# A change to a kernel

A Trainium2 kernel in raw Bass for eight cores. Each change is traced through the code before it is run; then its result is given, and at the end why.

## The inputs

From the reference program:

~~~python
D_MODEL = 1024
BATCH = 1
SEQ = 16384
DEPTH = 1
CHUNK = 64
D_A = D_MODEL
D_B = D_MODEL
GROUP = 64
CONV_A_WIDTH = 31
CONV_B_WIDTH = 3
D_FF = 4 * D_MODEL
N_ADA = 6
D_IN = 2 * D_A + 3 * D_B + 2 * D_MODEL
LN_EPS = 1e-5
DEEPNORM_ALPHA = (2.0 * DEPTH) ** 0.25
DEEPNORM_BETA = (8.0 * DEPTH) ** -0.25
kernel_name = "hybrid_conformer_shortconv_gated_block"
def setup_inputs(seed: int = 0) -> dict:
    key = jax.random.key(seed)
    ks = jax.random.split(key, 24)
    f32 = jnp.float32
    L, D = DEPTH, D_MODEL
    def nrm(k, shape, scale):
        return jax.random.normal(k, shape, f32) * scale
    return {
        "x": nrm(ks[0], (BATCH, SEQ, D), 1.0),
        "c": nrm(ks[1], (BATCH, D), 1.0),
        "w_ada": nrm(ks[2], (L, D, N_ADA * D), 0.2 * D ** -0.5),
        "b_ada": nrm(ks[3], (L, N_ADA * D), 0.02),
        "w_in": nrm(ks[4], (L, D, D_IN), D ** -0.5),
        "b_in": nrm(ks[5], (L, D_IN), 0.02),
        "conv_a_w": nrm(ks[6], (L, CONV_A_WIDTH, D_A), CONV_A_WIDTH ** -0.5),
        "conv_a_b": nrm(ks[7], (L, D_A), 0.02),
        "ln_a_g": 1.0 + nrm(ks[8], (L, D_A), 0.02),
        "ln_a_b": nrm(ks[9], (L, D_A), 0.02),
        "w_a_out": nrm(ks[10], (L, D_A, D), D_A ** -0.5),
        "b_a_out": nrm(ks[11], (L, D), 0.02),
        "conv_b_w": nrm(ks[12], (L, CONV_B_WIDTH, D_B), CONV_B_WIDTH ** -0.5),
        "w_b_out": nrm(ks[13], (L, D_B, D), D_B ** -0.5),
        "w_o": nrm(ks[14], (L, D, D), DEEPNORM_BETA * D ** -0.5),
        "b_o": nrm(ks[15], (L, D), 0.02),
        "ln1_g": 1.0 + nrm(ks[16], (L, D), 0.02),
        "ln1_b": nrm(ks[17], (L, D), 0.02),
        "w_up": nrm(ks[18], (L, D, D_FF), D ** -0.5),
        "b_up": nrm(ks[19], (L, D_FF), 0.02),
        "w_down": nrm(ks[20], (L, D_FF, D), DEEPNORM_BETA * D_FF ** -0.5),
        "b_down": nrm(ks[21], (L, D), 0.02),
        "ln2_g": 1.0 + nrm(ks[22], (L, D), 0.02),
        "ln2_b": nrm(ks[23], (L, D), 0.02),
    }
~~~

## The kernel

This version passes the check below. Parts that the changes do not touch are left out, as marked.

~~~python
import numpy as np
import concourse.bass as bass
import concourse.mybir as mybir
from concourse.bass_utils import run_bass_kernel_spmd
F32 = mybir.dt.float32
BF16 = mybir.dt.bfloat16
AF = mybir.ActivationFunctionType
ALU = mybir.AluOpType
NCORES = 8
D = 1024
KC = 8
SEQ = 16384
TPC = SEQ // NCORES
NB = 2
TB = TPC // NB
NS = TB // 512
NT = TB // 128
HALO = 32
R = 8
NPH = TB // R
HC = HALO // R
PW = NPH + HC
TW = R * PW
# ... lines 24 to 29 stand in the diff
LN_AT = [11, 8]
NORM_AT = [{**{("x", 12 + i): [i] for i in range(12)}, **{("g", i): [12 + i] for i in range(4)}},
           {**{("x", 9 + i): [2 * i, 2 * i + 1] for i in range(7)}, ("g", 0): [14], ("g", 1): [15]}]
SILU_AT = [{**{("x", 14 + i): [i] for i in range(10)}, **{("g", i): [10 + i] for i in range(6)}},
           {**{("x", 10 + i): [2 * i, 2 * i + 1] for i in range(6)}, **{("g", i): [12 + i] for i in range(4)}}]
DFF = 4096
FC = DFF // 128
ALPHA = float(2.0 ** 0.25)
# ... lines 38 to 48 left out
    def step(self, key, by=1):
        self.n += by
        self.book[self.name, key] = self.n
        return self.h, by
    def at(self, key):
        return self.h, (1 if self.told is None else self.told[self.name, key])
class Line:
# ... lines 56 to 58 left out
    def wait_ge(self, sem, val):
        k = str(sem)
        if self.past.get(k, 0) < val:
            self.eng.wait_ge(sem, val)
            self.past[k] = val
def build_program(told=None):
    nc = bass.Bass("TRN2", target_bir_lowering=False)
    pe, act, dve, pool, sp = nc.tensor, nc.scalar, nc.vector, nc.gpsimd, nc.sync
    P, A, V, G, S = Line(pe), Line(act), Line(dve), Line(pool), Line(sp)
    book = {}
    def sem(name):
        return Sem(nc, name, book, told)
    def din(name, shape):
        return nc.dram_tensor(name, shape, F32, kind="ExternalInput").ap()
    xs = din("xs", [TPC + HALO, D])
# ... lines 74 to 76 left out
    bg_d = din("bg", [128, 2048])
    bc_d = din("bc", [128, 6144])
    w_ada = din("w_ada", [D, 6 * D])
    w_in = din("w_in", [D, 7 * D])
    w_a_out = din("w_a_out", [D, D])
    w_b_out = din("w_b_out", [D, D])
    w_o = din("w_o", [D, D])
    w_up = din("w_up", [D, DFF])
    w_down = din("w_down", [DFF, D])
    y = nc.dram_tensor("y", [TPC, D], F32, kind="ExternalOutput").ap()
    x1d = nc.dram_tensor("x1d", [TPC, D], F32, kind="Internal").ap()
# ... lines 88 to 91 left out
    HSZ = TW * KC * 2
    OFF_H = [A0, A0 + HSZ]
# ... lines 94 to 96 left out
    OFF_CB = A0 + 5 * HSZ
    OFF_WT = OFF_CB + 32768
    OFF_TMP = OFF_WT + 10240
    OFF_TQ = OFF_TMP + 16384
# ... lines 101 to 103 left out
    def sb(off, shape, dtype, name):
        made[0] += 1
        return nc.alloc_sbuf_tensor_at("%s_%d" % (name, made[0]), list(shape), dtype, offset=lo + off).ap()
# ... lines 107 to 115 left out
    bob = sb(o, [128, D], BF16, "bob"); o += 2048
    bdb = sb(o, [128, D], BF16, "bdb"); o += 2048
    g1b = sb(o, [128, D], F32, "g1b"); o += 4096
    g2b = sb(o, [128, D], F32, "g2b"); o += 4096
# ... lines 120 to 136 left out
    sums = sb(OFF_TQ + 2304, [128, 2, 128], F32, "sums")
    ssum = sb(OFF_TQ + 3328, [128, NPH], F32, "ssum")
    halo = [sb(OFF_TQ + 1280 + i * 512, [128, KC, R, HC], BF16, "halo") for i in range(2)]
    bank = [nc.alloc_psum_tensor("bank%d" % i, [128, 512], F32).ap() for i in range(8)]
    wb = [sb(W0 + i * 8192, [128, 8, 512], BF16, "wb") for i in range(NWB)]
    wlast = [sb(o_, [128, 8, 512], BF16, "wlast") for o_ in (OFF_WT, OFF_TMP + 4096)]
    identf = sb(OFF_TMP, [128, 128], F32, "identf")
    cst_f = sb(OFF_TMP + 1024, [128, 160], F32, "cstf")
# ... lines 145 to 152 stand in the diff
          [sb(OFF_CB + i * 4096, [128, D], F32, "xt") for i in range(6)]]
    xn = [[sb(OFF_WT + i * 2048, [128, D], BF16, "xn") for i in range(5)],
          [sb(OFF_CB + 24576 + i * 2048, [128, D], BF16, "xn") for i in range(3)]]
    u = [sb(OFF_U, [128, KC, TW], BF16, "u") for b in range(NB)]
    ur = [sb(OFF_UR, [128, 4, R, 2, PW], BF16, "ur") for b in range(NB)]
    sg = [sb(OFF_TMP + i * 2048, [128, 512], F32, "sg") for i in range(3)]
    cbuf = [sb(OFF_CB, [128, 4, 2 * R, NPH], F32, "cbuf") for b in range(NB)]
    wt2 = [sb(OFF_WT + i * 5120, [128, 4, LAGS, 128], BF16, "wt") for i in range(2)]
    cbf = [sb(OFF_TMP + 6144 + i * 1024, [128, 512], BF16, "cbf") for i in range(4)]
    csq = [sb(OFF_TMP + 10240 + i * 1024, [128, 512], BF16, "csq") for i in range(4)]
    mean = sb(OFF_TMP + 14336, [128, NPH], F32, "mean")
    rstd = sb(OFF_TMP + 14848, [128, NPH], F32, "rstd")
    msq = sb(OFF_TMP + 15360, [128, NPH], F32, "msq")
    u2 = [sb(OFF_UR, [128, KC, TB], BF16, "u2") for b in range(NB)]
    nb = [sb(o_, [128, 2 * R, NPH], BF16, "nb") for o_ in [OFF_TMP + 6144, OFF_TMP + 10240, OFF_WT, OFF_WT + 4096]]
    p = [sb(off, [128, KC, TW], BF16, "p") for off in (OFF_P, OFF_H[0])]
# ... lines 169 to 175 stand in the diff
    NX = [4, 5]
    h2n = [[sb(o_, [128, D], BF16, "h2n") for o_ in [OFF_WT + 8192, OFF_CACT]],
           [sb(o_, [128, D], BF16, "h2n") for o_ in [OFF_TMP + 12288, OFF_TMP + 14336]]]
    h2T = [sb(OFF_H[b], [128, KC, TB], BF16, "h2T") for b in range(NB)]
    fT = sb(OFF_P, [128, FC, TB], BF16, "fT")
    rr = [sb(o_, [128, 512], BF16, "rr") for o_ in [OFF_WT + 8192, OFF_WT + 9216, OFF_TAB, OFF_TAB + 1024]]
    x1r = [sb(o_, [128, D], F32, "x1r") for o_ in [OFF_H[0] + i * 4096 for i in range(4)] + [OFF_CB + 16384 + i * 4096 for i in range(4)]]
    gt = [sb(OFF_TMP + i * 2048, [128, 512], F32, "gt") for i in range(2)]
# ... lines 184 to 192 left out
        return xs[HALO + b * TB:HALO + (b + 1) * TB].rearrange("(n r) d -> r n d", r=R)[t]
    def halfcols(b, kc, s):
        return phases(hT[b][:, kc, :])[:, 4 * s:4 * s + 4, HC:PW]
    def pcols(b, t, j, c):
        r0, r1 = CH[b][c]
        return t[:, j, r0 * PW:r1 * PW] if b == 0 else phases(t[:, j, :])[:, r0:r1, HC:PW]
    def pview(b, ap, c):
        r0, r1 = CH[b][c]
        return ap[:, 0:(r1 - r0) * PW] if b == 0 else ap[:, 0:(r1 - r0) * NPH].rearrange("p (r n) -> p r n", n=NPH)
    def pwidth(b, c):
        return (CH[b][c][1] - CH[b][c][0]) * (PW if b == 0 else NPH)
# ... lines 204 to 209 stand in the diff
    d_ur = [[sem("d_ur%d_%d" % (jb, c)) for c in range(3)] for jb in range(4)]
    d_u2 = [sem("d_u2_%d" % jb) for jb in range(4)]
    d_wo = [sem("d_wo%d" % h) for h in range(2)]
    d_wl = [sem("d_wl%d" % i) for i in range(2)]
    d_xr = [sem("d_xr%d" % i) for i in range(5)]
    d_x1s = [sem("d_x1s%d" % i) for i in range(5)]
    d_x1r = [sem("d_x1r%d" % t) for t in range(NT)]
    d_y = [sem("d_y%d" % t) for t in range(NT)]
    d_yh = [sem("d_yh%d" % h) for h in range(2)]
    p_tr, p_ada, p_gate, p_val = sem("p_tr"), sem("p_ada"), sem("p_gate"), sem("p_val")
    p_cv, p_st, p_gb, p_cb = sem("p_cv"), sem("p_st"), sem("p_gb"), sem("p_cb")
    p_mg, p_mv, p_pj, p_up, p_dn, p_dw = sem("p_mg"), sem("p_mv"), sem("p_pj"), sem("p_up"), sem("p_dn"), sem("p_dw")
    a_c, a_sd, a_h, a_mo, a_sg, a_cq, a_rs, a_nb, a_hn, a_rr = (sem(n) for n in (
        "a_c", "a_sd", "a_h", "a_mo", "a_sg", "a_cq", "a_rs", "a_nb", "a_hn", "a_rr"))
    v_k, v_bs, v_st, v_rc, v_xn, v_h, v_mod, v_mo, v_pr, v_hl, v_wt, v_cb, v_ln, v_nm, v_dg = (sem(n) for n in (
        "v_k", "v_bs", "v_st", "v_rc", "v_xn", "v_h", "v_mod", "v_mo", "v_pr", "v_hl", "v_wt", "v_cb", "v_ln", "v_nm", "v_dg"))
    v_sg, v_v, v_tb, v_mg, v_x1, v_af, v_l1, v_f, v_gt, v_xr, v_y, v_g, v_wo = (sem(n) for n in (
        "v_sg", "v_v", "v_tb", "v_mg", "v_x1", "v_af", "v_l1", "v_f", "v_gt", "v_xr", "v_y", "v_g", "v_wo"))
    g_id, g_bias, g_x, g_xb = sem("g_id"), sem("g_bias"), sem("g_x"), sem("g_xb")
    WG, WX, WGB, WM, WU, WD = [0, 18], [4, 22], [8, 26], [10, 28], [36, 50], [44, 58]
    def wev(i, part=0):
        whole = not (i < 2 or 10 <= i < 18 or 28 <= i < 36)
        return (d_wa if whole or part == 0 else d_wb)[i % NWB].at(i)
# ... lines 233 to 247 left out
    def pe_program():
        def trans(key, src, n, ready, prev):
# ... lines 250 to 258 left out
            i.then_inc(*p_tr.step(key))
# ... lines 260 to 263 left out
        def cols(nts, one):
# ... lines 265 to 267 left out
            for i_, nt in enumerate(nts):
                P.wait_ge(*d_ada[nt if nt < 4 else 4 + nt % 2].at(nt))
                for j in range(4):
                    c_ = i_ * 4 + j
                    for kc in range(KC):
                        i = pe.matmul(bank[bi][:, c_:c_ + 1], wada[nt][:, kc, j * 128:(j + 1) * 128], cact[:, kc:kc + 1],
                                      start=(kc == 0), stop=(kc == KC - 1))
            i.then_inc(*p_ada.step(nts))
        def gate(nt):
            bi, was = take(("ada", nt), (v_g, nt))
# ... lines 278 to 284 stand in the diff
        def pair(kind, b, j, c, wa, wv):
            jj = j % 4
            key = (kind, b, j, c)
            P.wait_ge(*wev(wa, jj // 2))
            for e in hT_ready(b, CH[b][c][1]):
                P.wait_ge(*e)
            bi, was = take(key + ("g",), (a_sg, key))
            if was:
# ... lines 293 to 301 left out
        def stats(b, m):
# ... lines 303 to 306 left out
            for k, src in enumerate((cbf[2 * m % 4], csq[2 * m % 4], cbf[(2 * m + 1) % 4], csq[(2 * m + 1) % 4])):
                i = pe.matmul(bank[6][32 * k:32 * k + 32, :], smask, src, start=(m == 0), stop=(m == 7))
            i.then_inc(*p_st.step((b, m)))
        def spread(b):
            P.wait_ge(*v_ln.at((b, "sum")))
            P.wait_ge(*d_sums.at(0))
# ... lines 313 to 328 left out
        def gb(b, j, s, wg):
# ... lines 330 to 345 left out
            for n_, (k3, o0, o1, r0, dn) in enumerate(seq):
# ... lines 347 to 349 left out
        def branch(b, br, g, idx, w):
# ... lines 351 to 355 left out
            mm8(grp4(bank[bi]), lambda kc: wb[w % NWB][:, kc, jj * 128:(jj + 1) * 128], lambda kc: halfcols(b, kc, s), p_mg.step(key))
# ... lines 357 to 360 left out
            for kc in range(KC):
                if br == 0:
                    P.wait_ge(*v_v.at((b, kc, s)))
                else:
                    P.wait_ge(*d_u2[kc // 2].at(b))
# ... lines 366 to 371 left out
                P.wait_ge(*was[0].at(was[1]))
                P.wait_ge(*v_wo.at((h, 3)))
                P.wait_ge(*v_mg.at((b, 7, t // 4)))
                mm8(bank[bi], lambda kc: mg[b][:, kc, t * 128:(t + 1) * 128], lambda kc: wo[h][:, kc, :], p_pj.step((b, t, h)))
        def glu(b):
            n = 0
            for g in range(2):
                wa, wv = WG[b] + 2 * g, WG[b] + 2 * g + 1
# ... lines 380 to 388 stand in the diff
            n = 0
            for g in range(2):
                wx, wc = WX[b] + 2 * g, WX[b] + 2 * g + 1
                for jj in range(4):
                    for c in range(len(CH[b])):
                        pair("p", b, 4 * g + jj, c, wx, wc)
                        for q in CONV_AT[b].get(n, ()):
                            conv(b, q)
                            if q > 2 and q % 2 == 1:
                                stats(b, (q - 3) // 2)
# ... lines 399 to 407 stand in the diff
        def gbs(b):
            for g in range(2):
                for jj in range(4):
# ... lines 411 to 419 stand in the diff
            for g in range(4):
                wB, wA = WM[b] + 2 * g, WM[b] + 2 * g + 1
                for br, idx in ((0, 0), (0, 1), (1, 0), (0, 2), (1, 1), (0, 3), (1, 2), (1, 3)):
                    branch(b, br, g, idx, wB if br == 0 else wA)
                    for t in range(NT):
                        gq, i_ = divmod(t, 3)
                        if b == 0 and n == 9 * gq + 8 + 2 * i_:
# ... lines 427 to 438 left out
        def up(b):
            n = 0
            for g in range(8):
                w = WU[b] + g
                for jj in range(4):
                    for s in range(NS):
# ... lines 445 to 458 left out
        def down(b):
# ... lines 460 to 469 left out
            for gq in range(4):
                w = WD[b] + gq
                for t in range(NT):
                    if gq == 0:
                        if t < 6:
                            P.wait_ge(*held[t][0].at(held[t][1]))
                        elif b == 0:
# ... lines 477 to 483 left out
                    elif t == NT - 1:
# ... lines 485 to 510 left out
    def gb_by_act(j, s):
        return s == 0 or j * NS + s >= 6
# ... lines 513 to 515 left out
    for b_ in range(NB):
        for g_ in range(2):
            for c_ in range(len(CH[b_])):
                for jj_ in range(4):
                    sg_seq["u", b_, 4 * g_ + jj_, c_] = 0
# ... lines 521 to 523 left out
        for j_ in range(8):
            for s_ in range(NS):
                sg_seq["gb", b_, j_, s_] = 0
        for g_ in range(4):
            for br_, idx_ in ((0, 0), (0, 1), (1, 0), (0, 2), (1, 1), (0, 3), (1, 2), (1, 3)):
                sg_seq["m", b_, br_, g_, idx_] = 0
    sg_at = [*sg_seq]
    sg_seq = {k: i for i, k in enumerate(sg_at)}
# ... lines 532 to 541 left out
    def act_program():
        def root(sl, n, eps, key):
            A.wait_ge(*v_st.at(key))
            act.activation(sl[2][:n, :], sl[1][:n, 1:2], AF.Sqrt, bias=eps[:n, :], scale=1.0).then_inc(*a_sd.step(key))
        def evac0(i):
            key = ("h", 0, i)
            A.wait_ge(*p_tr.at(key))
# ... lines 549 to 557 left out
        def evac(kind, b, t, nd):
            key = (kind, b, t)
            sc, sh = (SC1, SH1) if kind == "h" else (SC2, SH2)
            A.wait_ge(*p_tr.at(key))
            A.wait_ge(*v_mod.at((2, 3, 0, 1) if kind == "h" else (8, 9)))
# ... lines 563 to 567 left out
        def modulate(c):
            r0, r1 = CH[0][c]
            A.wait_ge(*v_mod.at((2, 3, 0, 1)))
            A.wait_ge(*v_h.at(("h", 0, r1)))
            A.wait_ge(*a_h.at(("h", 0, r1)))
# ... lines 573 to 576 left out
        def gate(key, src, n, func, col, done):
            A.wait_ge(*done)
            if sg_free(key):
                A.wait_ge(*sg_free(key))
            act.activation(sg_of(key)[:, 0:n], src[:, 0:n], func, bias=pvec[:, PV_BIN + col:PV_BIN + col + 1], scale=1.0).then_inc(*a_sg.step(key))
        def pair(kind, b, j, c):
            key = (kind, b, j, c)
            gate(key, bank[bank_of[key + ("g",)]], pwidth(b, c), AF.Sigmoid if kind == "u" else AF.Identity,
                 (8 if kind == "u" else 32) + j, p_gate.at(key))
        def squares(b, q):
# ... lines 587 to 594 stand in the diff
                A.wait_ge(*v_mg.at((0, 7, 1)))
            A.wait_ge(*v_cb.at((b, q)))
            src = cbuf[b][:, q // 4, (q % 4) * 4:(q % 4) * 4 + 4, :]
            act.activation(grp4(cbf[t]), src, AF.Identity)
            act.activation(grp4(csq[t]), src, AF.Square).then_inc(*a_cq.step((b, q)))
        def silus(b, k):
            jb, hh, part = k // 4, (k // 2) % 2, k % 2
            A.wait_ge(*v_nm.at((b, 2 * jb + hh, 1)))
            if k == 0:
                A.wait_ge(*p_cv.at((b, 15)))
# ... lines 605 to 610 left out
        def norm(b, t):
            k = t % NX[b]
            sl = slB[t % 4]
            A.wait_ge(*v_rc.at(("x0", b, t, "nm")))
            if t > 1:
                A.wait_ge(*p_tr.at(("h2", b, t - 2)))
            elif b == 0 and t == 0:
                A.wait_ge(*d_u2[3].at(1))
                A.wait_ge(*d_u2[2].at(1))
# ... lines 620 to 631 left out
        def xc(b):
            n = 0
            for j in range(8):
                for c in range(len(CH[b])):
# ... lines 636 to 638 left out
                    if n == LN_AT[b]:
                        A.wait_ge(*v_ln.at((b, "var")))
# ... lines 641 to 644 left out
        def gbs(b):
            for j in range(8):
                for s in range(NS):
                    key = ("gb", b, j, s)
                    if gb_by_act(j, s):
                        gate(key, bank[bank_of[key]], 512, AF.Identity, 16 + j, p_gb.at(key))
                    n = j * NS + s
                    for k in SILU_AT[b].get(("g", n), ()):
                        silus(b, k)
        def merge(b):
            n = 0
            for g in range(4):
                for br, idx in ((0, 0), (0, 1), (1, 0), (0, 2), (1, 1), (0, 3), (1, 2), (1, 3)):
                    key = (b, br, g, idx)
                    j = 2 * g + idx // 2
                    gate(("m",) + key, bank[bank_of[("mg",) + key]], 512, AF.Sigmoid, (48 if br == 0 else 40) + j, p_mg.at(key))
# ... lines 661 to 678 left out
        def up(b):
            for n in range(64):
                fc = n // 2
                A.wait_ge(*p_up.at((b, n)))
                if n > 3:
                    A.wait_ge(*v_f.at((b, n - 4)))
                elif b == 0 and n == 0:
                    A.wait_ge(*p_tr.at(("h2", 0, 7)))
                    A.wait_ge(*d_x1s[3].at((0, 7)))
                    A.wait_ge(*a_hn.at((0, 7)))
# ... lines 689 to 693 left out
        A.wait_ge(*d_pvec.at(0))
        act.activation(cact, pvec[:, PV_C:PV_C + 8], AF.Silu).then_inc(*a_c.step(0))
        A.wait_ge(*v_k.at("eps2"))
# ... lines 697 to 711 left out
    def dve_program():
# ... lines 713 to 721 left out
        def recip(sl, n, key, nm=False):
# ... lines 723 to 725 left out
            if nm:
                dve.tensor_scalar(sl[3][:n, :], sl[1][:n, 0:1], sl[2][:n, 0:1], -1.0, ALU.mult, ALU.mult).then_inc(*v_rc.step(key + ("nm",)))
        def xnorm(b, i):
# ... lines 729 to 731 left out
            if i >= m:
                V.wait_ge(*p_tr.at(("h", b, i - m)))
            elif b == 1:
                V.wait_ge(*a_nb.at((0, 15)))
            dve.tensor_scalar(xn[b][i % m][:n, :], xt[b][k][:n, :], sl[1][:n, 0:1], sl[2][:n, 0:1],
                              ALU.subtract, ALU.mult).then_inc(*v_xn.step((b, i)))
# ... lines 738 to 741 left out
        def evac0(i):
            key = ("h", 0, i)
            V.wait_ge(*p_tr.at(key))
# ... lines 745 to 753 left out
        def evac(kind, b, t, nd):
            key = (kind, b, t)
            sc, sh = (SC1, SH1) if kind == "h" else (SC2, SH2)
            V.wait_ge(*p_tr.at(key))
            psb = bank[7].bitcast(BF16).rearrange("p (k t) -> p k t", k=8)
            for kc in range(KC - nd, KC):
                out = hT[1][:, kc, t * PW + HC:(t + 1) * PW] if kind == "h" else h2T[b][:, kc, t * 128:(t + 1) * 128]
                i = dve.tensor_scalar(out, psb[:, kc, :], modT[:, sc + kc:sc + kc + 1], modT[:, sh + kc:sh + kc + 1], ALU.mult, ALU.add)
            i.then_inc(*v_h.step(key))
        def mod(nts, c_, dst, one):
            V.wait_ge(*p_ada.at(nts))
            return dve.scalar_tensor_tensor(modT[:, dst:dst + 8], bank[bank_of["cols", nts]][:, c_:c_ + 8], 1.0 if one else 0.0,
                                            pvec[:, PV_BADA + dst:PV_BADA + dst + 8], ALU.add, ALU.add)
        def gate(nt, gb):
            half = nt % 2
            V.wait_ge(*p_ada.at(nt))
            gh = gb[:, half * 512:(half + 1) * 512]
            dve.scalar_tensor_tensor(gh, bank[bank_of["ada", nt]], 1.0 / ALPHA, gh, ALU.mult, ALU.add).then_inc(*v_g.step(nt))
        def gate_bias(i, gb):
            V.wait_ge(*d_bg[i].at(0))
            dve.tensor_scalar(gb, gb, 1.0, 1.0 / ALPHA, ALU.add, ALU.mult).then_inc(*v_g.step(("bias", i)))
            V.wait_ge(v_g.h, v_g.n)
        def modulate(c):
# ... lines 777 to 779 left out
            for kc in range(5):
                view = hT[0][:, kc, r0 * PW:r1 * PW]
                i = dve.tensor_scalar(view, view, modT[:, SC1 + kc:SC1 + kc + 1], modT[:, SH1 + kc:SH1 + kc + 1], ALU.mult, ALU.add)
            i.then_inc(*v_mo.step(c))
        def pair(kind, b, j, c):
            key = (kind, b, j, c)
            dst = u[b] if kind == "u" else p[b]
# ... lines 787 to 789 left out
            dve.scalar_tensor_tensor(pcols(b, dst, j, c), pview(b, bank[bank_of[key + ("v",)]], c), pvec[:, col:col + 1],
                                     pview(b, sg_of(key), c), ALU.add, ALU.mult).then_inc(*v_pr.step(key + ("s",)))
            if b == 0:
                c0, c1 = CH[0][c][0] * PW, CH[0][c][1] * PW
                hv = phases(dst[:, j, c0:c1])[:, :, 0:HC]
                V.wait_ge(v_pr.h, v_pr.n)
                dve.tensor_scalar(hv, hv, mask_col, None, ALU.mult).then_inc(*v_pr.step(key + ("m",)))
# ... lines 797 to 802 left out
        def build_wt(b, q):
# ... lines 804 to 807 left out
            dve.tensor_tensor(wt2[q % 2].rearrange("p a m (c q) -> p (a m) c q", q=R), tab, msk, ALU.mult).then_inc(*v_wt.step((b, q)))
        def conv(b, q):
            V.wait_ge(*p_cv.at((b, q)))
            dve.tensor_tensor(cbuf[b][:, q // 4, (q % 4) * 4:(q % 4) * 4 + 4, :], grp4(bank[bank_of["cv", b, q]]),
                              pvec[:, PV_CAB + q * 4:PV_CAB + q * 4 + 4].unsqueeze(2).broadcast_to([128, 4, NPH]), ALU.add).then_inc(*v_cb.step((b, q)))
            if q + 2 < 16:
                build_wt(b, q + 2)
        def ln_sums(b):
            V.wait_ge(*p_st.at((b, 7)))
# ... lines 817 to 824 stand in the diff
            V.wait_ge(v_ln.h, v_ln.n)
            dve.scalar_tensor_tensor(rstd, bank[7][:, NPH:2 * NPH], 1.0 / D, msq, ALU.mult, ALU.subtract).then_inc(*v_ln.step((b, "var")))
        def norm_sub(b, i):
            jb, hh, part = i // 4, (i // 2) % 2, i % 2
            v_ = cbuf[b][:, jb, hh * 8:(hh + 1) * 8, :]
            if part:
                V.wait_ge(v_nm.h, v_nm.n)
            dve.tensor_tensor(v_, v_, (rstd if part else mean).unsqueeze(1).broadcast_to([128, 8, NPH]),
                              ALU.mult if part else ALU.subtract).then_inc(*v_nm.step((b, 2 * jb + hh, part)))
        def build_dg3(b, j):
            dve.tensor_tensor(dg3[j % 2], ident.unsqueeze(1).broadcast_to([128, 3, 128]),
                              pvec[:, PV_CBW + j * 3:PV_CBW + j * 3 + 3].unsqueeze(2).broadcast_to([128, 3, 128]), ALU.mult).then_inc(*v_dg.step((b, j)))
        def glu(b):
            if b == 1:
                V.wait_ge(*p_mv.at((0, 0, 3, 3)))
                put_halo(0, u[1])
            n = 0
            for g in range(2):
                for c in range(len(CH[b])):
                    for jj in range(4):
                        pair("u", b, 4 * g + jj, c)
                        if b == 0 and n == 0:
# ... lines 847 to 857 stand in the diff
        def xc(b):
            if b == 0:
                V.wait_ge(*d_wtab.at(0))
                V.wait_ge(*p_tr.at(("h", 0, 8)))
# ... lines 862 to 867 stand in the diff
                for c in range(len(CH[b])):
                    pair("p", b, j, c)
                    for q in CONV_AT[b].get(n, ()):
                        conv(b, q)
                    if n == LN_AT[b]:
                        ln_sums(b)
                        ln_var(b)
                    if n == LN_AT[b] + 1:
                        V.wait_ge(*a_rs.at(b))
                        dve.reciprocal(rstd, rstd).then_inc(*v_ln.step((b, "rstd")))
                        V.wait_ge(v_ln.h, v_ln.n)
                        build_dg3(b, 0)
# ... lines 880 to 888 stand in the diff
                keep_halo(1, p[0])
        def gbs(b):
            for j in range(8):
                for s in range(NS):
                    key = ("gb", b, j, s)
                    n = j * NS + s
                    if not gb_by_act(j, s):
                        V.wait_ge(*p_gb.at(key))
                        col = PV_BIN + 16 + j
                        dve.tensor_scalar(sg_of(key), bank[bank_of[key]], pvec[:, col:col + 1], None, ALU.add).then_inc(*v_sg.step(key))
                        V.wait_ge(v_sg.h, v_sg.n)
                    else:
                        V.wait_ge(*a_sg.at(key))
                    V.wait_ge(*p_cb.at((b, j, s)))
                    dve.tensor_tensor(v[b][:, j, s * 512:(s + 1) * 512], bank[bank_of["cb", b, j, s]], sg_of(key), ALU.mult).then_inc(*v_v.step((b, j, s)))
                    if s == NS - 1 and j + 2 < 8:
# ... lines 905 to 913 stand in the diff
            V.wait_ge(*d_wo[h].at(0))
            part = wo[h][:, 2 * k:2 * k + 2, :]
            dve.tensor_tensor(part, part, g1b[:, h * 512:(h + 1) * 512].unsqueeze(1).broadcast_to([128, 2, 512]), ALU.mult).then_inc(*v_wo.step((h, k)))
        def merge(b):
            n = 0
            for g in range(4):
                for br, idx in ((0, 0), (0, 1), (1, 0), (0, 2), (1, 1), (0, 3), (1, 2), (1, 3)):
# ... lines 921 to 925 left out
                    V.wait_ge(*d_u2[0].at(b))
                    V.wait_ge(*d_u2[1].at(b))
                    if v_mg.n:
                        V.wait_ge(v_mg.h, v_mg.n)
                    if br == 0:
                        dve.tensor_tensor(tb[s], src, sg_of(("m",) + key), ALU.mult).then_inc(*v_tb.step(key))
                    else:
                        dve.scalar_tensor_tensor(tb[2], src, pvec[:, PV_BAO + j:PV_BAO + j + 1], sg_of(("m",) + key),
                                                 ALU.add, ALU.mult).then_inc(*v_tb.step(key))
# ... lines 935 to 947 left out
        def affine(dst, sl, gcol, bcol):
            dve.scalar_tensor_tensor(dst, dst, sl[1][:, 0:1], gcol, ALU.subtract, ALU.mult).then_inc(*v_af.step(v_af.n))
            V.wait_ge(v_af.h, v_af.n)
            return dve.scalar_tensor_tensor(dst, dst, sl[2][:, 0:1], bcol, ALU.mult, ALU.add)
        def p3(b, t, lag, lags):
# ... lines 953 to 961 left out
            if lag == lags[1]:
                recip(slA[t % 4], 128, ("x1", b, t))
                V.wait_ge(*d_bc.at(0))
# ... lines 965 to 971 left out
        def up(b):
            for n in range(64):
# ... lines 974 to 977 left out
                dve.tensor_tensor(fT[:, fc, s * 512:(s + 1) * 512], rr[n % 4], rr[n % 4], ALU.mult).then_inc(*v_f.step((b, n)))
# ... lines 979 to 981 left out
        def down(b):
            def resid(h, t):
                hs = slice(h * 512, (h + 1) * 512)
                V.wait_ge(*p_dn.at((b, h, t)))
                if b == 0 and h == 0 and t == 0:
                    V.wait_ge(*p_tr.at(("h2", 1, 7)))
                    V.wait_ge(*d_x1s[2].at((1, 7)))
                dve.tensor_tensor(gt[t % 2], bank[t], g2b[:, hs], ALU.mult).then_inc(*v_gt.step((b, h, t)))
# ... lines 990 to 997 left out
            def out(t):
                recip(sl5[t], 128, ("y", b, t))
                V.wait_ge(*d_bc.at(1))
# ... lines 1001 to 1026 left out
        V.wait_ge(*d_cst.at(0))
        dve.tensor_copy(cmask, cst_f).then_inc(*v_k.step("cmask"))
        V.wait_ge(*d_pvec.at(0))
# ... lines 1030 to 1033 left out
            glu(b)
            xc(b)
            gbs(b)
            merge(b)
        for b in range(NB):
            up(b)
            down(b)
    def pool_program():
# ... lines 1042 to 1053 stand in the diff
            pool.dma_start(out=wb[i % NWB], in_=wsrc(w, r0, c0)).then_inc(*d_wa[i % NWB].step(i, 16))
        def first_half(i, w, c0):
            if i >= NWB:
                G.wait_ge(*wfree[i - NWB][0].at(wfree[i - NWB][1]))
            pool.dma_start(out=wb[i % NWB][:, :, 0:256], in_=wsrc(w, 0, c0, 256)).then_inc(*d_wa[i % NWB].step(i, 16))
        def other_half(i, w, c0):
            pool.dma_start(out=wb[i % NWB][:, :, 256:512], in_=wsrc(w, 0, c0, 256)).then_inc(*d_wb[i % NWB].step(i, 16))
        def merge_w(b, n):
            i, g = WM[b] + n, n // 2
            first_half(i, w_in, (6144 if n % 2 == 0 else 5120) + g * 256)
            other_half(i, w_b_out if n % 2 == 0 else w_a_out, g * 256)
        def up_w(b, g):
            whole(WU[b] + g, w_up, 0, g * 512)
        def down_w(b, n):
            whole(WD[b] + n, w_down, (n % 4) * 1024, (n // 4) * 512)
        def down_last(b):
            for i in range(2):
                pool.dma_start(out=wlast[i], in_=wsrc(w_down, (2 + i) * 1024, 512)).then_inc(*d_wl[i].step(b, 16))
        def bias(b, t):
            k = t % NX[b]
            G.wait_ge(*d_xr[k].at((b, t)))
            pool.tensor_tensor(x1[b][k], x1[b][k], bob, ALU.add).then_inc(*g_x.step((b, t)))
        def bias_down(b):
            for t in range(NT):
                G.wait_ge(*d_x1r[t].at(b))
                pool.tensor_tensor(x1r[t], x1r[t], bdb, ALU.add).then_inc(*g_xb.step((b, t)))
        def front(b):
            if b == 1:
                whole(WG[1], w_in, 0, 1024)
# ... lines 1083 to 1099 stand in the diff
        pool.affine_select(out=identf, in_=identf, pattern=[[-1, 128]], compare_op=ALU.is_equal,
                           fill=0.0, base=0, channel_multiplier=1).then_inc(*g_id.step(1))
        for nt in (2, 3, 0, 1):
            ada(nt)
        first_half(0, w_in, 1024)
        first_half(1, w_in, 0)
        other_half(0, w_in, 1280)
# ... lines 1107 to 1127 stand in the diff
        merge_w(1, 1)
        G.wait_ge(*a_nb.at((1, 3)))
        pool.dma_start(out=wo[0], in_=wsrc(w_o, 0, 0)).then_inc(*d_wo[0].step(0, 16))
        G.wait_ge(*a_nb.at((1, 7)))
        pool.dma_start(out=wo[1], in_=wsrc(w_o, 0, 512)).then_inc(*d_wo[1].step(0, 16))
        merge_w(1, 2)
        merge_w(1, 3)
        G.wait_ge(*g_bias.at("o"))
        bias(0, 0)
        bias(0, 1)
        merge_w(1, 4)
        bias(0, 2)
        merge_w(1, 5)
        bias(0, 3)
        bias(0, 4)
        merge_w(1, 6)
        bias(0, 5)
        merge_w(1, 7)
# ... lines 1146 to 1165 left out
        G.wait_ge(*a_hn.at((1, 6)))
        G.wait_ge(*d_x1s[3].at((1, 3)))
        G.wait_ge(*d_x1s[4].at((1, 4)))
        G.wait_ge(*d_x1s[0].at((1, 5)))
        G.wait_ge(*d_x1s[1].at((1, 6)))
        down_last(0)
        G.wait_ge(*g_bias.at("d"))
# ... lines 1173 to 1179 left out
        G.wait_ge(*p_dn.at((0, 1, 7)))
# ... lines 1181 to 1184 left out
    def sp_program():
        def load_x(b, i):
# ... lines 1187 to 1189 left out
            sp.dma_start(out=xt[b][k][:n, :], in_=src).then_inc(*d_x[b][k].step(i, 16))
        def relayout(b, jb, c):
            for j in (2 * jb, 2 * jb + 1):
                S.wait_ge(*v_pr.at(("u", b, j, c, "m" if b == 0 else "s")))
            if b == 1:
                S.wait_ge(*v_hl.at(("put", 0)))
            for r in range(*CH[b][c]):
                i = sp.dma_start(out=ur[b][GC * r:GC * (r + 1), jb], in_=u[b][:, 2 * jb:2 * jb + 2, r * PW:(r + 1) * PW])
                i.then_inc(*d_ur[jb][c].step(b, 16))
        def back(b, jb):
            S.wait_ge(*a_nb.at((b, 4 * jb + 3)))
            for q in range(R):
                i = sp.dma_start(out=u2[b][:, 2 * jb:2 * jb + 2, q * NPH:(q + 1) * NPH], in_=nb[jb][q:128:R])
                i.then_inc(*d_u2[jb].step(b, 16))
        def load_x1(b, t):
            k = t % NX[b]
            if t >= NX[b]:
                S.wait_ge(*a_hn.at((b, t - NX[b])))
                S.wait_ge(*d_x1s[k].at((b, t - NX[b])))
            elif b == 0:
                S.wait_ge(*d_u2[(2, 3, 1, 1)[t]].at(1))
                if t == 3:
                    S.wait_ge(*p_cv.at((1, 15)))
            else:
                if t < 2:
                    S.wait_ge(*a_hn.at((0, 4 + t)))
                    S.wait_ge(*d_x1s[t].at((0, 4 + t)))
                else:
                    S.wait_ge(*v_mg.at((1, 7, 1)))
            sp.dma_start(out=x1[b][k], in_=xrows(b, t)).then_inc(*d_xr[k].step((b, t), 16))
        def store_x1(b, t):
            k = t % NX[b]
            S.wait_ge(*v_l1.at((b, t)))
            sp.dma_start(out=drows(x1d, b, t), in_=x1[b][k]).then_inc(*d_x1s[k].step((b, t), 16))
        def down(b):
            for t in (4, 5, 6, 7, 0, 1, 2, 3):
                S.wait_ge(*d_x1s[t % NX[b]].at((b, t)))
                if b == 0:
                    S.wait_ge(*p_pj.at((1, 7, 1)))
                    S.wait_ge(*p_up.at((0, 63)))
                elif t < NT - 1:
                    S.wait_ge(*d_y[t].at(0))
                else:
                    S.wait_ge(*d_yh[0].at(0))
                    S.wait_ge(*d_yh[1].at(0))
                sp.dma_start(out=x1r[t], in_=drows(x1d, b, t)).then_inc(*d_x1r[t].step(b, 16))
            for t in range(NT - 1):
                S.wait_ge(*v_y.at((b, t, 1)))
                sp.dma_start(out=drows(y, b, t), in_=x1r[t]).then_inc(*d_y[t].step(b, 16))
            for h in range(2):
                hs = slice(h * 512, (h + 1) * 512)
                S.wait_ge(*v_y.at((b, NT - 1, h)))
                sp.dma_start(out=drows(y, b, NT - 1)[:, hs], in_=x1r[NT - 1][:, hs]).then_inc(*d_yh[h].step(b, 16))
        sp.dma_start(out=pvec, in_=pvec_d).then_inc(*d_pvec.step(0, 16))
        for i in range(9):
            load_x(0, i)
        sp.dma_start(out=cst_f, in_=cst_d[:, 0:160]).then_inc(*d_cst.step(0, 16))
        sp.dma_start(out=sums.rearrange("p a b -> p (a b)"), in_=cst_d[:, 160:416]).then_inc(*d_sums.step(0, 16))
        for b in range(NB):
            for g in range(2):
# ... lines 1250 to 1258 stand in the diff
                for i in range(4):
# ... lines 1260 to 1275 stand in the diff
            store_x1(0, t)
            load_x1(0, t + 4)
        for t in range(4, 8):
            store_x1(0, t)
        for t in range(5):
            load_x1(1, t)
        for t in range(3):
            store_x1(1, t)
# ... lines 1284 to 1286 left out
        S.wait_ge(*v_l1.at((1, 7)))
        sp.dma_start(out=bc, in_=bc_d[:, 2048:4096]).then_inc(*d_bc.step(1, 16))
        down(0)
        down(1)
        for t in range(NT - 1):
            S.wait_ge(*d_y[t].at(1))
        S.wait_ge(*d_yh[0].at(1))
        S.wait_ge(*d_yh[1].at(1))
# ... lines 1295 to 1301 left out
def kernel(x, c, w_ada, b_ada, w_in, b_in, conv_a_w, conv_a_b, ln_a_g, ln_a_b, w_a_out, b_a_out, conv_b_w, w_b_out,
           w_o, b_o, ln1_g, ln1_b, w_up, b_up, w_down, b_down, ln2_g, ln2_b):
    f = lambda a: np.ascontiguousarray(np.asarray(a, dtype=np.float32))
    x2 = f(x).reshape(SEQ, D)
# ... lines 1306 to 1317 left out
    caw = f(conv_a_w).reshape(31, D)
# ... lines 1319 to 1334 left out
    ba = f(b_ada).reshape(6, D)
    for i, sec in enumerate((0, 1, 3, 4)):
# ... lines 1337 to 1342 left out
    bg = np.ascontiguousarray(np.broadcast_to(np.concatenate([ba[2], ba[5]])[None, :], (128, 2 * D)))
    bcv = np.concatenate([f(v_).reshape(-1) for v_ in (ln1_g, ln1_b, ln2_g, ln2_b, b_o, b_down)])
    bcm = np.ascontiguousarray(np.broadcast_to(bcv[None, :], (128, 6 * D)))
    wts = dict(w_ada=f(w_ada).reshape(D, 6 * D), w_in=f(w_in).reshape(D, 7 * D), w_a_out=f(w_a_out).reshape(D, D),
               w_b_out=f(w_b_out).reshape(D, D), w_o=f(w_o).reshape(D, D), w_up=f(w_up).reshape(D, DFF),
               w_down=f(w_down).reshape(DFF, D))
    in_maps = []
    for k in range(NCORES):
        xsk = np.zeros((TPC + HALO, D), np.float32)
# ... lines 1352 to 1365 left out
    return out.reshape(1, SEQ, D).astype(np.float32)
~~~

## The check

Each version is built for the chip and then run in the instruction-level simulator with its race detector on. The run must end, and the outputs must be finite and agree with the reference within bounds. A version can fail by a data race, a semaphore race, a deadlock, NaN or inf, wrong values, a read of memory that it has not written, or a refusal by the build. The simulator fills memory that was never written with NaN and refuses most reads of bytes that still belong to an earlier tile. The race detector takes semaphore waits and drains, with what follows from them, as order. Queue order serves between TensorE's matmuls and transposes, except in the row-tile case below; on another engine it does not order a compute instruction's write after an earlier compute instruction's read, whatever the distance. It also counts as data races, when nothing orders them, two engines on one PSUM bank and 32-partition quadrant, reads included; two matmuls from different row tiles of one tiling mode into one bank and quadrant; and two Pool instructions in which different Q7 cores both read or both write the same 16 partitions, the cores being counted from each operand's start partition. A wait on an engine's compute instruction covers its earlier compute instructions. Most reads of SBUF or PSUM bytes last written under another tensor's name are refused, padding included.

## Change 1, to the kernel above

~~~diff
--- before.py
+++ after.py
@@ -24,6 +24,7 @@
 GC = 16
 NG = D // GC
 LAGS = 5
+GATE_AT = {8: 4, 10: 5, 12: 10, 14: 11}
 CH = [[(0, 3), (3, 6), (6, 8)], [(0, 4), (4, 8)]]
 CONV_AT = [{n: [q for q in ((3 * n + 1) // 2, (3 * n + 1) // 2 + 1)[:2 - n % 2] if q < 16] for n in range(11)},
            {n: [2 * n, 2 * n + 1] for n in range(8)}]
@@ -145,8 +146,10 @@
     wada = {}
     for nt in range(4):
         wada[nt] = sb(OFF_CB + nt * 8192, [128, 8, 512], BF16, "wada")
-    for nt in range(4, 12):
+    for nt in range(6, 10):
         wada[nt] = sb(OFF_H[1] + (nt % 2) * 8192, [128, 8, 512], BF16, "wada")
+    for i, nt in enumerate((4, 5, 10, 11)):
+        wada[nt] = sb(OFF_CB + i * 8192, [128, 8, 512], BF16, "wada")
     hT = [sb(OFF_H[b], [128, KC, TW], BF16, "hT") for b in range(NB)]
     xt = [[sb(o_, [128, D], F32, "xt") for o_ in
            [OFF_TMP + 12288] + [OFF_P + i * 4096 for i in range(4)] + [OFF_UR + i * 4096 for i in range(4)]],
@@ -169,7 +172,7 @@
     v = [sb(OFF_U, [128, KC, TB], BF16, "v") for b in range(NB)]
     mg = [sb(off, [128, KC, TB], BF16, "merged") for off in (OFF_P, OFF_CB + 16384)]
     tb = [sb(OFF_TMP + 6144 + i * 2048, [128, 512], F32, "tb") for i in range(3)]
-    bst = sb(OFF_TMP + 12288, [128, D], F32, "bstage")
+    bst = [sb(OFF_H[0] + i * 4096, [128, D], F32, "bstage") for i in range(2)]
     wo = [sb(OFF_CB + h * 8192, [128, 8, 512], BF16, "wo") for h in range(2)]
     x1 = [[sb(o_, [128, D], F32, "x") for o_ in [OFF_WT, OFF_WT + 4096, OFF_TMP + 12288, OFF_TAB]],
           [sb(o_, [128, D], F32, "x") for o_ in [OFF_WT, OFF_WT + 4096] + [OFF_TMP + i * 4096 for i in range(3)]]]
@@ -204,6 +207,7 @@
     d_pvec, d_cst, d_sums, d_wtab, d_bc, d_bst = sem("d_pvec"), sem("d_cst"), sem("d_sums"), sem("d_wtab"), sem("d_bc"), sem("d_bst")
     d_bg = [sem("d_bg%d" % i) for i in range(2)]
     d_ada = [sem("d_ada%d" % i) for i in range(4)] + [sem("d_adah%d" % i) for i in range(2)]
+    d_gt = {nt: sem("d_gt%d" % nt) for nt in (4, 5, 10, 11)}
     d_wa = [sem("d_wa%d" % i) for i in range(NWB)]
     d_wb = [sem("d_wb%d" % i) for i in range(NWB)]
     d_x = [[sem("d_x%d_%d" % (b, i)) for i in range(len(xt[b]))] for b in range(NB)]
@@ -278,7 +282,7 @@
             if was:
                 P.wait_ge(*was[0].at(was[1]))
             P.wait_ge(*v_k.at("cactb"))
-            P.wait_ge(*d_ada[4 + nt % 2].at(nt))
+            P.wait_ge(*d_gt[nt].at(0))
             for kc in range(KC):
                 i = pe.matmul(bank[bi], cactb[:, kc, :], wada[nt][:, kc, :], start=(kc == 0), stop=(kc == KC - 1))
             i.then_inc(*p_ada.step(nt))
@@ -380,9 +384,8 @@
                 for c in range(len(CH[b])):
                     for jj in range(4):
                         pair("u", b, 4 * g + jj, c, wa, wv)
-                        if b == 0 and n == 18:
-                            gate(4)
-                            gate(5)
+                        if b == 1 and n in GATE_AT:
+                            gate(GATE_AT[n])
                         n += 1
                 wfree[wa] = wfree[wv] = (p_val, ("u", b, 4 * g + 3, len(CH[b]) - 1))
         def xc(b):
@@ -399,9 +402,9 @@
                         if n == LN_AT[b]:
                             stats(b, 7)
                             spread(b)
-                        if b == 0 and n == 8:
+                        if b == 0 and n == 12:
                             cols((6, 7), False)
-                        if b == 0 and n == 19:
+                        if b == 0 and n == 22:
                             cols((8, 9), True)
                         n += 1
                 wfree[wx] = wfree[wc] = (p_val, ("p", b, 4 * g + 3, len(CH[b]) - 1))
@@ -411,9 +414,6 @@
                     for s in range(NS):
                         j = 4 * g + jj
                         gb(b, j, s, WGB[b] + g)
-                        if b == 0 and j * NS + s == 11:
-                            gate(10)
-                            gate(11)
                 wfree[WGB[b] + g] = (p_gb, ("gb", b, 4 * g + 3, 1))
         def merge(b):
             n = 0
@@ -587,8 +587,6 @@
             t = q % 4
             if q > 3:
                 A.wait_ge(*p_st.at((b, q // 2 - 2)))
-            elif b == 1 and q == 2:
-                A.wait_ge(*g_bias.at("d"))
             elif b == 0 and q == 0:
                 A.wait_ge(*v_k.at("cmask"))
             elif b == 1 and q == 0:
@@ -817,8 +815,6 @@
             dve.tensor_reduce(ssum, grp4(bank[6]).rearrange("p s n -> p n s"), mybir.AxisListType.X, ALU.add).then_inc(*v_ln.step((b, "sum")))
         def ln_var(b):
             V.wait_ge(*p_st.at((b, "spread")))
-            if b == 1:
-                V.wait_ge(*g_bias.at("d"))
             dve.tensor_scalar(mean, bank[7][:, 0:NPH], 1.0 / D, None, ALU.mult).then_inc(*v_ln.step((b, "mean")))
             V.wait_ge(v_ln.h, v_ln.n)
             dve.tensor_tensor(msq, mean, mean, ALU.mult).then_inc(*v_ln.step((b, "msq")))
@@ -847,11 +843,11 @@
                             modulate(1)
                         if b == 0 and n == 4:
                             modulate(2)
-                        if b == 0 and n == 18:
-                            gate_bias(0, g1b)
-                            gate_bias(1, g2b)
-                            gate(4, g1b)
-                            gate(5, g1b)
+                        if b == 1 and n in GATE_AT:
+                            nt = GATE_AT[n]
+                            if nt % 2 == 0:
+                                gate_bias(nt // 10, (g1b, g2b)[nt // 10])
+                            gate(nt, (g1b, g2b)[nt // 10])
                         n += 1
             if b == 0:
                 keep_halo(0, u[0])
@@ -862,6 +858,7 @@
             build_wt(b, 0)
             build_wt(b, 1)
             if b == 1:
+                V.wait_ge(*g_bias.at("d"))
                 put_halo(1, p[1])
             n = 0
             for j in range(8):
@@ -880,9 +877,9 @@
                         build_dg3(b, 1)
                     for i in NORM_AT[b].get(("x", n), ()):
                         norm_sub(b, i)
-                    if b == 0 and n == 8:
+                    if b == 0 and n == 12:
                         mod((6, 7), 0, SH2, False).then_inc(*v_mod.step((6, 7)))
-                    if b == 0 and n == 19:
+                    if b == 0 and n == 22:
                         mod((8, 9), 0, SC2, True).then_inc(*v_mod.step((8, 9)))
                     n += 1
             if b == 0:
@@ -905,9 +902,6 @@
                         build_dg3(b, j + 2)
                     for i in NORM_AT[b].get(("g", n), ()):
                         norm_sub(b, i)
-                    if b == 0 and n == 11:
-                        gate(10, g2b)
-                        gate(11, g2b)
                     if b == 1 and n >= 8:
                         scale_wo((n - 8) // 4, n % 4)
         def scale_wo(h, k):
@@ -1042,12 +1036,19 @@
         def wsrc(w, r0, c0, n=512):
             return w.rearrange("(kc p) c -> p kc c", p=128)[:, r0 // 128:r0 // 128 + 8, c0:c0 + n]
         def ada(nt):
-            if nt in (6, 7):
-                G.wait_ge(*p_ada.at(nt - 2))
-            elif nt >= 8:
-                G.wait_ge(*p_ada.at((6, 7) if nt < 10 else (8, 9)))
+            if nt >= 8:
+                G.wait_ge(*p_ada.at((6, 7)))
             s_ = d_ada[nt if nt < 4 else 4 + nt % 2]
             pool.dma_start(out=wada[nt], in_=wsrc(w_ada, 0, nt * 512)).then_inc(*s_.step(nt, 16))
+        def gates():
+            G.wait_ge(*p_tr.at(("h", 1, 7)))
+            for nt in (4, 5, 10, 11):
+                pool.dma_start(out=wada[nt], in_=wsrc(w_ada, 0, nt * 512)).then_inc(*d_gt[nt].step(0, 16))
+        def biases():
+            for i, (dst, g_, nt) in enumerate(((bob, g1b, 5), (bdb, g2b, 11))):
+                G.wait_ge(*v_g.at(nt))
+                G.wait_ge(*d_bst.at(i))
+                pool.tensor_tensor(dst, bst[i], g_, ALU.mult).then_inc(*g_bias.step("od"[i]))
         def whole(i, w, r0, c0):
             if i >= NWB:
                 G.wait_ge(*wfree[i - NWB][0].at(wfree[i - NWB][1]))
@@ -1083,17 +1084,20 @@
                 whole(WG[1] + 1, w_in, 0, 0)
                 whole(WG[1] + 2, w_in, 0, 1536)
                 whole(WG[1] + 3, w_in, 0, 512)
+                gates()
             whole(WX[b], w_in, 0, 4096)
             whole(WX[b] + 1, w_in, 0, 3072)
+            if b == 1:
+                biases()
+            whole(WX[b] + 2, w_in, 0, 4608)
+            whole(WX[b] + 3, w_in, 0, 3584)
             if b == 0:
                 ada(6)
                 ada(7)
-            whole(WX[b] + 2, w_in, 0, 4608)
-            whole(WX[b] + 3, w_in, 0, 3584)
+            whole(WGB[b], w_in, 0, 2048)
             if b == 0:
                 ada(8)
                 ada(9)
-            whole(WGB[b], w_in, 0, 2048)
             whole(WGB[b] + 1, w_in, 0, 2560)
         pool.memset(identf, 1.0).then_inc(*g_id.step(0))
         G.wait_ge(g_id.h, 1)
@@ -1107,21 +1111,9 @@
         other_half(1, w_in, 256)
         whole(2, w_in, 0, 1536)
         whole(3, w_in, 0, 512)
-        ada(4)
-        ada(5)
         pool.dma_start(out=wtab.rearrange("p a b -> p (a b)"), in_=wtab_d).then_inc(*d_wtab.step(0, 16))
         front(0)
-        ada(10)
-        ada(11)
-        for n in range(4):
-            merge_w(0, n)
-        G.wait_ge(*v_g.at(5))
-        G.wait_ge(*d_bst.at(0))
-        pool.tensor_tensor(bob, bst, g1b, ALU.mult).then_inc(*g_bias.step("o"))
-        G.wait_ge(*v_g.at(11))
-        G.wait_ge(*d_bst.at(1))
-        pool.tensor_tensor(bdb, bst, g2b, ALU.mult).then_inc(*g_bias.step("d"))
-        for n in range(4, 8):
+        for n in range(8):
             merge_w(0, n)
         front(1)
         merge_w(1, 0)
@@ -1250,9 +1242,6 @@
                 for c in range(len(CH[b])):
                     for jb in (2 * g, 2 * g + 1):
                         relayout(b, jb, c)
-                if b == 0 and g == 0:
-                    for i, gb_ in enumerate((g1b, g2b)):
-                        sp.dma_start(out=gb_, in_=bg_d[:, i * D:(i + 1) * D]).then_inc(*d_bg[i].step(0, 16))
             for jb in range(4):
                 back(b, jb)
             if b == 0:
@@ -1260,16 +1249,17 @@
                     S.wait_ge(*a_nb.at((0, 2 * i + 1)))
                     load_x(1, i)
                 sp.dma_start(out=bc, in_=bc_d[:, 0:2048]).then_inc(*d_bc.step(0, 16))
-                S.wait_ge(*d_u2[1].at(0))
-                sp.dma_start(out=bst, in_=bc_d[:, 4096:5120]).then_inc(*d_bst.step(0, 16))
-                S.wait_ge(*g_bias.at("o"))
-                sp.dma_start(out=bst, in_=bc_d[:, 5120:6144]).then_inc(*d_bst.step(1, 16))
                 for i in range(4, 6):
                     S.wait_ge(*a_nb.at((0, 2 * i + 1)))
                     load_x(1, i)
                 for i in range(6, 8):
                     S.wait_ge(*v_xn.at((1, i - 6)))
                     load_x(1, i)
+                for i, gb_ in enumerate((g1b, g2b)):
+                    sp.dma_start(out=gb_, in_=bg_d[:, i * D:(i + 1) * D]).then_inc(*d_bg[i].step(0, 16))
+                S.wait_ge(*p_mg.at((0, 1, 3, 3)))
+                for i in range(2):
+                    sp.dma_start(out=bst[i], in_=bc_d[:, 4096 + i * D:4096 + (i + 1) * D]).then_inc(*d_bst.step(i, 16))
         for t in range(4):
             load_x1(0, t)
         for t in range(4):
~~~

### Trace

1. Hunks, in order.
 - `GATE_AT` is new: PE/DVE trip to ada column block.
 - `wada[6..9]` stay at OFF_H[1]; `wada[4,5,10,11]` move to OFF_CB + 0, 8192, 16384, 24576.
 - `bst` becomes two fp32 tiles at OFF_H[0] and OFF_H[0]+4096.
 - `d_gt` adds one semaphore per gate block; PE `gate` waits on it.
 - PE `glu` issues the gates in b=1 instead of b=0; `cols` go to n=12 and 22; the gates leave `gbs`.
 - ACT `squares` and DVE `ln_var` lose their `g_bias` waits.
 - DVE `glu`, `xc` and `gbs` change to match; `xc(1)` gains `g_bias.at("d")`.
 - Pool: `ada` waits change; `gates()` and `biases()` are new; `front` is reordered and the old inline code removed.
 - SP: the `bg` loads move later; the two `bst` loads follow `p_mg.at((0, 1, 3, 3))`, both on `d_bst`.

2. `GATE_AT` by hand. In b=1, CH has two chunks, so n runs 2·2·4 = 16 trips, 0..15. n=8 gives nt 4, n=10 gives 5, n=12 gives 10, n=14 gives 11. On DVE, nt=4 calls `gate_bias(0, g1b)`, nt=10 calls `gate_bias(1, g2b)`, and the odd blocks call none. `nt // 10` selects g1b for 4 and 5 and g2b for 10 and 11. `nt % 2` selects the half. All four are reached, in the same order on PE and DVE.

3. Are the OFF_CB bytes free for the new wada? Each tile is 8·512·2 = 8192 bytes, so four fill 32768, ending at OFF_WT. Earlier owners are wada[0..3], cbuf[0], xt[1] (six × 4096) and xn[1] (from +24576). `gates()` waits `p_tr.at(("h", 1, 7))`, the last transpose of block 1. Each transpose follows its xnorm, which has read xt and xn. The xt loads waited a_nb(0, 2i+1), and the first xn write waits a_nb(0,15), so cbuf[0] is consumed too. This is ordered.

4. Who overwrites them next? `conv(1, q)` writes cbuf[1] after `V.wait_ge(*p_cv.at((b, q)))`. PE issues that conv in xc(1), after all gates of glu(1), and a wait on PE covers its earlier instructions. That closes the other end.

5. Can `gates()` stall forever? The transposes for block 1 are issued in merge(0), at n = 9·gq+8+2·i: 8, 10, 12, 17, 19, 21, 26, 28. The merge(0) weights precede front(1) on Pool. WG[1]..WG[1]+3 are requested before `gates()`, so glu(1) has its weights as well as its gates. `biases()` needs v_g(11), which is DVE at n=14 of glu(1), and that needs only things already requested. xc(1) waits g_bias("d"), and WX[1]+2 comes after on Pool, needed only later. No cycle appears in the printed lines; NWB and `take` are left out.

6. Columns 6..9. `ada(6)`, `ada(7)` are now first at OFF_H[1], the place that block 4, 5 took unwaited before. `ada(8)` and `ada(9)` wait p_ada (6,7), so the reuse of both slots is ordered. cols at n=12 and n=22 fall inside the 24 trips of xc(0). DVE `mod` sits at the same n, after the n=11 statistics. `d_ada[4 + nt % 2]` now counts 6 then 8 (or 7 then 9), and the second step follows a PE read of the first. No mixing there.

7. The removed `g_bias` waits. They kept csq[2], csq[3] (TMP+12288, +13312) and mean/rstd/msq (+14336..) away from the old bstage at TMP+12288. bstage no longer lives there. nb[1] of b=0 (TMP+10240..14336) also covers csq. `squares(1, 0)` waits v_mg (0,7,1), and DVE merge waited `d_u2[1].at(b)` before its tb work, so the store of nb[1] is over. For mean, `p_st.at((b, "spread"))` follows PE's wait on v_ln "sum", which covers every earlier DVE read. The removals hold.

8. New bst bytes: hT[0] and p[1] share OFF_H[0]. SP waits p_mg (0,1,3,3), the last branch of merge(0), so all PE reads of hT[0] are done. p[1] is first written by `put_halo(1, p[1])` after g_bias("d"), which covers both Pool reads. Memory order around these tiles is sound provided that each read of bst truly follows its own load.

9. That proviso is tested now. The SP loop runs i=0, then i=1:
`sp.dma_start(out=bst[i], ...).then_inc(*d_bst.step(i, 16))`
There is no wait between. d_bst goes 0→16→32 with two DMAs in flight on one semaphore; the told values are 16 for key 0 and 32 for key 1. Pool waits `d_bst.at(0)`, that is ≥16, and reads bst[0]. Does issue order on SP make the first sixteen increments belong to the first load? The Trainium skill's DMA page says no. Each participating engine posts its own +1, engines finish independently, and with two DMAs in flight on one semaphore a threshold for the first can pass on the second's early completions.

10. Is there another order between load 0 landing and load 1 starting? In the old code SP waited `g_bias.at("o")` before the second load, and Pool had waited d_bst(0) before that, so the first had fully landed. That wait went with the single buffer. Pool's other wait, v_g(5), comes from DVE gate(5), which depends on d_bg, d_gt and p_ada, none on d_bst. After the p_mg wait nothing separates the loads. So increments of load 1 can meet the wait for 16, and bst[0] may then be read before it is whole. The neighbours use distinct semaphores (`d_bg[i]`, `d_gt[nt]`, `d_yh[h]`), and the relayout loop shares one only while its readers wait for the full total.

11. Remaining places. The `bg` loads have a semaphore each, and g1b/g2b first get read by gate_bias after d_bg[i]. scale_wo reads g1b after xc(1)'s g_bias wait, which covers v_g(5). Operands of the Pool multiply are SBUF tiles of the former shapes and dtypes. cactb is read later than before; its placement is left out. h2n at OFF_CACT is written only after a DVE step past the gates.

12. Weighing. The slot moves and the removed waits hold. The fault is the shared `d_bst`: the wait for 16 can be met by increments of either load, on every schedule in which Pool reaches it. The stale read of bst[0] is only its possible consequence. The expected failure is a semaphore race on `d_bst`.

Verdict before the run: it fails with a semaphore race (chance of passing: 6 in 100).

### Result

The version failed with a semaphore race.

~~~text
SemaphoreRace: Pool (I-11219) waits for semaphore $105 d_bst >= 16, which can be met by SP (I-11505) (incremented it to 16) and also by SP (I-11506) (incremented it to 32): on hardware the wait may pass after either.
~~~

## Trying a fix

Steps 9 and 10 found it. Pool's wait, I-11219, is `d_bst.at(0)`, 16 on semaphore $105; I-11505 is the bst[0] load, reaching 16, and I-11506 the bst[1] load, reaching 32. Each of the two `bst` loads is given its own semaphore, so SP need not wait between them.

~~~diff
--- before.py
+++ after.py
@@ -205,5 +205,6 @@
     def pwidth(b, c):
         return (CH[b][c][1] - CH[b][c][0]) * (PW if b == 0 else NPH)
-    d_pvec, d_cst, d_sums, d_wtab, d_bc, d_bst = sem("d_pvec"), sem("d_cst"), sem("d_sums"), sem("d_wtab"), sem("d_bc"), sem("d_bst")
+    d_pvec, d_cst, d_sums, d_wtab, d_bc = sem("d_pvec"), sem("d_cst"), sem("d_sums"), sem("d_wtab"), sem("d_bc")
+    d_bst = [sem("d_bst%d" % i) for i in range(2)]
     d_bg = [sem("d_bg%d" % i) for i in range(2)]
     d_ada = [sem("d_ada%d" % i) for i in range(4)] + [sem("d_adah%d" % i) for i in range(2)]
@@ -1048,5 +1049,5 @@
             for i, (dst, g_, nt) in enumerate(((bob, g1b, 5), (bdb, g2b, 11))):
                 G.wait_ge(*v_g.at(nt))
-                G.wait_ge(*d_bst.at(i))
+                G.wait_ge(*d_bst[i].at(0))
                 pool.tensor_tensor(dst, bst[i], g_, ALU.mult).then_inc(*g_bias.step("od"[i]))
         def whole(i, w, r0, c0):
@@ -1260,5 +1261,5 @@
                 S.wait_ge(*p_mg.at((0, 1, 3, 3)))
                 for i in range(2):
-                    sp.dma_start(out=bst[i], in_=bc_d[:, 4096 + i * D:4096 + (i + 1) * D]).then_inc(*d_bst.step(i, 16))
+                    sp.dma_start(out=bst[i], in_=bc_d[:, 4096 + i * D:4096 + (i + 1) * D]).then_inc(*d_bst[i].step(0, 16))
         for t in range(4):
             load_x1(0, t)
~~~

Each bst tile now has one load and one semaphore that only this load raises, so the wait for 16 before each Pool multiply means that its own tile has landed. No wait is added, so no cycle can arise. The patch uses one more semaphore; the printed declarations seem to leave room. The remaining risk is a fault of the moved gate tiles or of a left-out line that this race hid. Chance of passing: 88 in 100.

The patched version passed the check.

The run confirms that the patched version passes the check, though it was not run on a chip. The patch cures the fault: a wait for 16 on `d_bst[i]` can be met by load i alone. It adds no wait and keeps the two loads free to overlap; what it gives up is one more semaphore. That the printed declarations leave room for it was a guess at left-out lines. Separate semaphores were not the only cure: with the shared `d_bst`, a wait on SP for the first load's 16 before it issues the second would also do, at the price of the overlap.

## Why change 1 failed

The rule is the one in the skill's DMA page and in the message: the engines of a DMA finish independently, so with two in flight on one semaphore a count of 16 may mix both. Before the change, SP's wait on `g_bias.at("o")` let the second load start only after Pool had passed its wait for the first.

On a chip the `bob` multiply could read an incomplete `bst[0]` (not run); the hazard is real there, not only an objection of the checker.

The trace in hindsight. The forecast was right, and by the real cause. Step 9 decided it with "There is no wait between", and step 10 found the lost order.

Step 3 is false where it says "The xt loads waited a_nb(0, 2i+1)": only loads 0 to 5 do; loads 6 and 7 wait `v_xn.at((1, i - 6))`. Its conclusion stands, because they follow an xnorm that waited a_nb(0, 15). Step 3 is also false where it says that the xnorm has read xn: `dve.tensor_scalar(xn[b][i % m][:n, :], ...)` writes xn, and it is the transpose behind `p_tr` that reads it, so the wait in `gates()` still covers both tiles.

Step 10's remark on the relayout readers, step 11's on OFF_CACT, and step 5's weight slots rest on left-out lines. The patched version keeps the moved tiles and dropped waits, which settles those doubts for the check.

To carry over. When a buffer is doubled and the wait that separated its two DMA loads is removed, check whether both loads still increment one semaphore while a reader waits for less than their total. If so, give each load in flight its own semaphore or keep a wait between them; sharing one is safe where every reader waits for the full total.
